# A change to a kernel

A Trainium2 kernel in Tile. Each change is traced through the code before it is run; then its result is given, and at the end why.

## The inputs

From the reference program:

~~~python
D_MODEL = 2048
BATCH = 1
SEQ = 256
DEPTH = 2
N_META = 16
BLOCK = 128
FRONT_PAD = (-N_META) % BLOCK
N_A_LAYERS = DEPTH // 2
N_B_LAYERS = DEPTH - N_A_LAYERS
RWKV_HEAD = 64
RWKV_HEADS = D_MODEL // RWKV_HEAD
LORA_DECAY = 96
LORA_ICLR = 96
LORA_VRES = 64
LORA_GATE = 256
SB_HEAD = 128
SB_HEADS = D_MODEL // SB_HEAD
D_FF = -(-8 * D_MODEL // (3 * 256)) * 256
RMS_EPS = 1e-6
GN_EPS = 64e-5
kernel_name = 'hybrid_rwkv7_stickbreaking_yoco'
_drawn_inputs = setup_inputs
def setup_inputs(seed: int = 0) -> dict:
    key = jax.random.key(seed)
    ks = iter(jax.random.split(key, 48))
    f32 = jnp.float32
    def nrm(shape, scale):
        return jax.random.normal(next(ks), shape, f32) * scale
    def unif(shape, lo, hi):
        return jax.random.uniform(next(ks), shape, f32, lo, hi)
    D, F, NA, NB = D_MODEL, D_FF, N_A_LAYERS, N_B_LAYERS
    d_in = D ** -0.5
    d_out = D ** -0.5 * (2 * DEPTH) ** -0.5
    return {
        'x': nrm((BATCH, SEQ, D), 1.0),
        'meta_tokens': nrm((N_META, D), 1.0),
        'mix_norm_g': 1.0 + nrm((DEPTH, D), 0.02),
        'ffn_norm_g': 1.0 + nrm((DEPTH, D), 0.02),
        'ffn_w_gate': nrm((DEPTH, D, F), d_in),
        'ffn_w_up': nrm((DEPTH, D, F), d_in),
        'ffn_w_down': nrm((DEPTH, F, D), F ** -0.5 * (2 * DEPTH) ** -0.5),
        'rwkv_mu': unif((NA, 6, D), 0.0, 1.0),
        'rwkv_w_r': nrm((NA, D, D), d_in),
        'rwkv_w_k': nrm((NA, D, D), d_in),
        'rwkv_w_v': nrm((NA, D, D), d_in),
        'rwkv_w_o': nrm((NA, D, D), d_out),
        'rwkv_dec_w0': unif((NA, D), -6.0, -1.0),
        'rwkv_dec_w1': nrm((NA, D, LORA_DECAY), d_in),
        'rwkv_dec_w2': nrm((NA, LORA_DECAY, D), 0.1 * LORA_DECAY ** -0.5),
        'rwkv_a_w0': nrm((NA, D), 0.1),
        'rwkv_a_w1': nrm((NA, D, LORA_ICLR), d_in),
        'rwkv_a_w2': nrm((NA, LORA_ICLR, D), 0.1 * LORA_ICLR ** -0.5),
        'rwkv_g_w1': nrm((NA, D, LORA_GATE), d_in),
        'rwkv_g_w2': nrm((NA, LORA_GATE, D), LORA_GATE ** -0.5),
        'rwkv_k_k': 0.85 + nrm((NA, D), 0.02),
        'rwkv_k_a': 1.0 + nrm((NA, D), 0.02),
        'rwkv_r_k': nrm((NA, RWKV_HEADS, RWKV_HEAD), 0.1),
        'rwkv_gn_w': 1.0 + nrm((NA, D), 0.02),
        'rwkv_gn_b': nrm((NA, D), 0.02),
        'rwkv_v_w0': 1.0 + nrm((NA - 1, D), 0.1),
        'rwkv_v_w1': nrm((NA - 1, D, LORA_VRES), d_in),
        'rwkv_v_w2': nrm((NA - 1, LORA_VRES, D), 0.1 * LORA_VRES ** -0.5),
        'kv_norm_g': 1.0 + nrm((D,), 0.02),
        'sb_w_k': nrm((D, D), d_in),
        'sb_w_v': nrm((D, D), d_in),
        'sb_k_gain': 1.0 + nrm((SB_HEAD,), 0.02),
        'sb_w_q': nrm((NB, D, D), d_in),
        'sb_q_gain': 1.0 + nrm((NB, SB_HEAD), 0.02),
        'sb_w_o': nrm((NB, D, D), d_out),
    }
def setup_inputs(seed=0):
    import zlib
    import numpy as np
    out = dict(_drawn_inputs(seed))
    spreads = {}
    factors = {'mix_norm_g': 5.106,
     'ffn_norm_g': 40.744,
     'rwkv_dec_w1': 64.0,
     'rwkv_dec_w2': 64.0,
     'rwkv_a_w0': 4.422,
     'rwkv_a_w1': 4.77,
     'rwkv_a_w2': 4.758,
     'rwkv_k_k': 200.0,
     'rwkv_k_a': 8.0,
     'rwkv_gn_w': 200.0,
     'rwkv_gn_b': 200.0,
     'kv_norm_g': 200.0,
     'sb_k_gain': 200.0,
     'sb_q_gain': 200.0,
     'rwkv_dec_w0': 3.689}
    for name, (base, spread) in spreads.items():
        noise = np.random.default_rng([zlib.crc32(name.encode()), seed]).standard_normal(out[name].shape)
        drawn = base * np.exp(spread * noise) if base else spread * noise
        out[name] = jnp.asarray(drawn.astype(out[name].dtype))
    for name, factor in factors.items():
        out[name] = (out[name] * factor).astype(out[name].dtype)
    return out
~~~

## The kernel

This version passes the check below. Parts that the changes do not touch are left out, as marked.

~~~python
import math
from contextlib import ExitStack
import numpy as np
import concourse.bacc as bacc
import concourse.bass as bass
import concourse.tile as tile
from concourse import mybir
from concourse.bass_utils import run_bass_kernel_spmd
F32 = mybir.dt.float32
F32R = mybir.dt.float32r
AF = mybir.ActivationFunctionType
ALU = mybir.AluOpType
PSUM = bass.MemoryType.PSUM
D = 2048
NK = D // 128
META = 16
SEQ = 256
T = META + SEQ
F = 5632
NQ = 4
FB = F // 128 // NQ
HD = 64
C = 64
NCH = 4
RMS_EPS = 1e-6
GN_EPS = 64e-5
DEC_C = -math.exp(-0.5)
VEC = ["mu0", "mu1", "mu2", "mu3", "mu4", "mu5", "dec_w0", "a_w0", "k_k", "k_a", "r_k",
# ... lines 29 to 40 stand in the diff
    def put(name, a):
        nonlocal pos
        a = np.asarray(a, np.float32).reshape(128, -1)
        CONST[name] = (pos, a.shape[1])
        cols.append(a)
        pos += a.shape[1]
    p = np.arange(128)
    i64 = np.arange(64)
    blk = (p[:, None] // 64 == p[None, :] // 64).astype(np.float32)
    put("onesD", np.full((128, 128), 1.0 / D))
    put("ones", np.ones((128, 128)))
    put("ones128", np.full((128, 128), 1.0 / 128))
    put("ident", np.eye(128))
    put("blk", blk)
    put("blk64", blk / 64)
    put("cen", np.eye(128) - blk / 64)
    put("tri", (p[:, None] > p[None, :]))
    pi = p[:, None] % 64
    eye64 = (pi == i64[None, :])
# ... lines 60 to 69 stand in the diff
    sel = np.zeros((128, 62))
    sel[:64, 30] = 1
    sel[64:, 31] = 1
    put("sel", sel)
    q = np.arange(SEQ) + META
    a0 = p[:, None] < q[None, :]
    a1 = (128 + p[:, None]) < q[None, 112:]
    k2 = 144 + p[:, None]
    a2 = (k2 >= 256) & (k2 < q[None, 240:])
    amask = np.concatenate([a0, a1, a2], 1)
    put("nmask", -amask.astype(np.float32))
    reset = np.ones(T)
    reset[0] = 0
    reset[META::C] = 0
    put("reset", np.tile(reset, (128, 1)))
    return np.ascontiguousarray(np.concatenate(cols, 1))
CONST_ARR = _consts()
NCONST = CONST_ARR.shape[1]
class Builder:
# ... lines 89 to 94 left out
    def dump(self, name, kt, ap):
        if name in self.dbg:
            n = ap.shape[1]
            self.nc.sync.dma_start(self.dbg[name][kt * 128:kt * 128 + ap.shape[0], :n], ap)
    def cst(self, name):
        o, n = CONST[name]
        return self.consts[:, o:o + n]
    def vec(self, name, k):
        if name in VEC:
            i = VEC.index(name) * NK + k
            return self.vecs[:, i:i + 1]
        i = self.dvec[name] + k
        return self.dv[:, i:i + 1]
    def weights(self, src, nk, m):
        nc = self.nc
        raw = self.wraw.tile([128, nk * m], F32, name="raw", tag="raw")
        nc.sync.dma_start(raw, src)
        out = []
        step = max(1, 512 // m)
        for k0 in range(0, nk, step):
            k1 = min(nk, k0 + step)
            n = (k1 - k0) * m
            hi = self.whl.tile([128, n], F32R, name="whi", tag="whi")
            lo = self.whl.tile([128, n], F32R, name="wlo", tag="wlo")
            s = slice(k0 * m, k1 * m)
            nc.scalar.copy(hi, raw[:, s])
            nc.vector.tensor_tensor(lo, raw[:, s], hi.bitcast(F32), ALU.subtract)
            for k in range(k1 - k0):
                out.append((hi[:, k * m:(k + 1) * m], lo[:, k * m:(k + 1) * m]))
        return out
    def mm3(self, out, w, acts, n0, n1):
        nc = self.nc
        nk = len(w)
        for k in range(nk):
            wh, wl = w[k]
            xh, xl = acts[k]
            nc.tensor.matmul(out, wh, xh[:, n0:n1], start=k == 0, stop=False)
            nc.tensor.matmul(out, wh, xl[:, n0:n1], start=False, stop=False)
            nc.tensor.matmul(out, wl, xh[:, n0:n1], start=False, stop=k == nk - 1)
    def proj(self, src, acts, nk=NK, m=128, n0=0, n1=T):
        w = self.weights(src, nk, m)
        ps = self.pmm.tile([128, 512], F32, name="mm", tag="mm")
# ... lines 137 to 139 left out
    def proj_steps(self, src, acts, n0=0, step=None):
        nc = self.nc
        step = step or PSTEP
        w = self.weights(src, NK, 128)
        ps = self.pmm.tile([128, 512], F32, name="mm", tag="mm")
        out = ps[:, :T - n0]
        for k in range(NK):
            wh, wl = w[k]
            xh, xl = acts[k]
            xh, xl = xh[:, n0:], xl[:, n0:]
            nc.tensor.matmul(out, wh, xh, start=k == 0, stop=False)
            nc.tensor.matmul(out, wh, xl, start=False, stop=False)
            nc.tensor.matmul(out, wl, xh, start=False, stop=k == NK - 1)
            if k % step == step - 1:
                yield 1
        return out
    def split(self, src, pool, tag):
        nc = self.nc
        n = src.shape[1]
        hi = pool.tile([128, T], F32R, name="hi", tag=tag)
        lo = pool.tile([128, T], F32R, name="lo", tag=tag)
        nc.scalar.copy(hi[:, :n], src)
        nc.vector.tensor_tensor(lo[:, :n], src, hi[:, :n].bitcast(F32), ALU.subtract)
        return hi, lo
    def split_gain(self, src, g, n0):
        nc = self.nc
        hi = self.xs.tile([128, T], F32R, name="hi", tag="xs")
        lo = self.xs.tile([128, T], F32R, name="lo", tag="xs")
        nc.scalar.activation(hi[:, n0:], src[:, n0:], AF.Copy, scale=g)
        nc.vector.scalar_tensor_tensor(lo[:, n0:], src[:, n0:], g, hi[:, n0:].bitcast(F32),
                                       ALU.mult, ALU.subtract)
        return hi, lo
    def build(self):
        tc, nc = self.tc, self.nc
        with ExitStack() as ctx:
            cp = ctx.enter_context(tc.tile_pool(name="cp", bufs=1))
            self.xs = ctx.enter_context(tc.tile_pool(name="xs", bufs=64))
# ... lines 177 to 183 stand in the diff
            nc.scalar.dma_start(self.consts, self.a["consts"])
            self.dvec = {"hdw0": 0, "ha0": NK, "hka": 2 * NK, "oka": 3 * NK}
            self.dv = cp.tile([128, 4 * NK + 4], F32, name="dv")
            b = 4 * NK
            nc.vector.memset(self.dv[:, b:b + 1], RMS_EPS)
            nc.vector.memset(self.dv[:, b + 1:b + 2], GN_EPS)
            nc.vector.memset(self.dv[:, b + 2:b + 3], 1.0)
            self.eps = self.dv[:, b:b + 1]
            self.gneps = self.dv[:, b + 1:b + 2]
            self.one = self.dv[:, b + 2:b + 3]
# ... lines 194 to 203 stand in the diff
            self.qgain = self.dv[:, b + 3:b + 4]
            nc.vector.tensor_scalar(self.qgain, self.vecs[:, nv + 1:nv + 2], 128.0 ** -0.5, None,
                                    ALU.mult)
            self.rstd_p = ctx.enter_context(tc.tile_pool(name="rstd", bufs=1))
            self.time_mix()
            if self.stop == "tm":
                return
            with ExitStack() as c2:
                self.kr = c2.enter_context(tc.tile_pool(name="kr", bufs=32))
                self.hp = c2.enter_context(tc.tile_pool(name="hp", bufs=NK))
                self.tp = c2.enter_context(tc.tile_pool(name="tp", bufs=3))
                self.acc = c2.enter_context(tc.tile_pool(name="acc", bufs=2))
                self.wo_first()
                if self.stop == "h1":
                    return
                self.ffn(0, 0)
                if self.stop == "h2":
                    return
                self.attention()
                if self.stop == "h3":
                    return
                self.ffn(1, META)
    def time_mix(self):
        tc, nc, a = self.tc, self.nc, self.a
        hid = self.tc.tile_pool(name="hid", bufs=1)
        self.hid_ctx = ExitStack()
        hid = self.hid_ctx.enter_context(hid)
        self.kp = self.hid_ctx.enter_context(tc.tile_pool(name="kp", bufs=NK))
        with ExitStack() as ctx:
            ph = ctx.enter_context(tc.tile_pool(name="ph", bufs=1))
            pt = ctx.enter_context(tc.tile_pool(name="pt", bufs=3))
            hn = [ph.tile([128, T + 1], F32, name=f"hn{k}", tag=f"hn{k}") for k in range(NK)]
            xx = [ph.tile([128, T], F32, name=f"xx{k}", tag=f"xx{k}") for k in range(NK)]
            ss = self.psc.tile([128, 512], F32, name="ss", tag="sc")
            for k in range(NK):
                nc.sync.dma_start(xx[k], a["xT"][:, k, :])
            for k in range(NK):
                sq = pt.tile([128, T], F32, name="sq", tag="tmp")
                nc.scalar.activation(sq, xx[k], AF.Square)
                nc.tensor.matmul(ss[:, :T], self.cst("onesD"), sq, start=k == 0, stop=k == NK - 1)
            rstd = self.rstd_of(ss[:, :T])
            for k in range(NK):
                nc.vector.memset(hn[k][:, 0:1], 0.0)
                nc.vector.scalar_tensor_tensor(hn[k][:, 1:], xx[k], self.vec("g_mix0", k), rstd,
                                               ALU.mult, ALU.mult)
                nc.vector.tensor_tensor(xx[k], hn[k][:, :T], hn[k][:, 1:], ALU.subtract)
                self.dump("hn", k, hn[k][:, 1:])
            def mix(i):
                out = []
                for k in range(NK):
                    x = pt.tile([128, T], F32, name="xi", tag="tmp")
                    nc.vector.scalar_tensor_tensor(x, xx[k], self.vec(f"mu{i}", k), hn[k][:, 1:],
                                                   ALU.mult, ALU.add)
                    out.append(self.split(x, self.xs, "xs"))
                return out
            xk = mix(2)
            kq = self.psc.tile([32, 512], F32, name="kq", tag="sc")
            self.k = []
            for m in range(NK):
                ps = self.proj(a["w_k"][m], xk)
                kt = self.kp.tile([128, T], F32, name="kt", tag="kp")
                nc.scalar.copy(kt, ps)
                self.dump("k", m, kt)
                self.k.append(kt)
                s2 = pt.tile([128, T], F32, name="s2", tag="tmp")
                nc.scalar.activation(s2, kt, AF.Square, scale=self.vec("k_k", m))
                o, _ = CONST["sel"]
                nc.tensor.matmul(kq[:, :T], self.consts[:, o + 30 - 2 * m:o + 62 - 2 * m], s2,
                                 start=m == 0, stop=m == NK - 1)
# ... lines 273 to 276 left out
            nc.scalar.activation(t2, t, AF.Sqrt)
            nc.vector.reciprocal(self.rk, t2)
# ... lines 279 to 282 left out
            nc.scalar.activation(self.hw, ps, AF.Tanh)
            xa = mix(4)
            ps = self.proj(a["a_w1"], xa, m=96)
            self.ha = hid.tile([96, T], F32, name="ha")
            nc.scalar.copy(self.ha, ps)
            xg = mix(5)
            self.hg = []
            for j in range(2):
                ps = self.proj(a["g_w1"][j], xg)
                g = hid.tile([128, T], F32, name=f"hg{j}", tag=f"hg{j}")
                nc.scalar.activation(g, ps, AF.Tanh, scale=0.5)
                nc.vector.tensor_scalar(g, g, 0.5, 0.5, ALU.mult, ALU.add)
                self.hg.append(g)
            self.xr = mix(0)
            self.xv = mix(3)
        self.o = []
# ... lines 299 to 304 stand in the diff
    def interleave(self, make, stride):
        gens = []
        tick = 0
        p = 0
        while gens or p < NK:
            if p < NK and tick >= p * stride:
                gens.append(make(p))
                p += 1
# ... lines 313 to 316 left out
    def rstd_of(self, ms):
        nc = self.nc
        r = self.rstd_p.tile([128, T], F32, name="rstd", tag="rstd")
        n = ms.shape[1]
        t = self.rstd_p.tile([128, T], F32, name="rstdt", tag="rstdt")
        nc.scalar.activation(t[:, :n], ms, AF.Sqrt, bias=self.eps)
        nc.vector.reciprocal(r[:, :n], t[:, :n])
        self.newton(r[:, :n], ms, RMS_EPS, t[:, :n])
        return r[:, :n]
    def newton(self, r, x, eps, t):
        V = self.nc.vector
        V.tensor_tensor(t, r, r, ALU.mult)
        V.scalar_tensor_tensor(t, x, eps, t, ALU.add, ALU.mult)
        V.tensor_scalar(t, t, -0.5, 1.5, ALU.mult, ALU.add)
        V.tensor_tensor(r, r, t, ALU.mult)
    def pair(self, p, sp):
        nc, a = self.nc, self.a
        V = nc.vector
        A = nc.scalar
# ... lines 336 to 346 stand in the diff
        zw = self.pmm.tile([128, 512], F32, name="zw", tag="mm")
        PE.matmul(zw[:, :T], w2[:96, 0:128], self.hw, start=True, stop=True)
        L = t272("L")
        ld = t272("ld")
# ... lines 351 to 376 stand in the diff
                      self.cst("ident")[:32, 2 * p:2 * p + 2].unsqueeze(2).to_broadcast([32, 2, 64]))
        PE.matmul(rn[:, :T], sel, self.rk, start=True, stop=True)
        kk = t272("kk")
# ... lines 380 to 557 stand in the diff
        yield 1
        gp = bank("gp")
        PE.matmul(gp[:, :T], w2[:, 256:384], self.hg[0], start=True, stop=False)
        PE.matmul(gp[:, :T], w2[:, 384:512], self.hg[1], start=False, stop=True)
        o = self.kp.tile([128, T], F32, name="o", tag="kp")
        V.tensor_tensor(o, y, gp[:, :T], ALU.mult)
        self.dump("o", p, o)
        self.o.append(o)
    def finish_h(self, k, n0, first, gains):
        nc = self.nc
        h = self.h[k]
        sq = self.tp.tile([128, T], F32, name="sq", tag="tmp")
        nc.scalar.activation(sq[:, n0:], h[:, n0:], AF.Square)
        if first:
            self.sqacc = self.acc.tile([128, T], F32, name="sqacc", tag="sqacc")
            nc.vector.tensor_copy(self.sqacc[:, n0:], sq[:, n0:])
        else:
            nc.vector.tensor_tensor(self.sqacc[:, n0:], self.sqacc[:, n0:], sq[:, n0:], ALU.add)
        return [self.split_gain(h, self.vec(g, k), n0) for g in gains]
    def norm_rstd(self, n0):
        nc = self.nc
        ms = self.psc.tile([128, 512], F32, name="ms", tag="sc")
        nc.tensor.matmul(ms[:, :T - n0], self.cst("onesD"), self.sqacc[:, n0:], start=True, stop=True)
        return self.rstd_of(ms[:, :T - n0])
    def wo_first(self):
# ... lines 583 to 585 left out
        for m in range(NK):
# ... lines 587 to 589 left out
            nc.vector.tensor_tensor(h, h, ps, ALU.add)
            self.dump("h1", m, h)
            self.h.append(h)
            acts.append(self.finish_h(m, 0, m == 0, ["g_ffn0"])[0])
        self.hx = acts
        self.rs = self.norm_rstd(0)
    def ffn(self, layer, n0):
# ... lines 597 to 601 left out
        hx, rs = self.hx, self.rs
        for q in range(NQ):
            acts = []
            for j in range(FB):
                gp = self.proj(a[f"w_gate{layer}"][q * FB + j], hx, n0=n0)
                t = self.tp.tile([128, T], F32, name="t", tag="tmp")
                nc.vector.tensor_tensor(t[:, :n], gp, rs, ALU.mult)
# ... lines 609 to 612 left out
                nc.vector.tensor_tensor(u[:, :n], up, rs, ALU.mult)
                nc.vector.tensor_tensor(s[:, :n], s[:, :n], u[:, :n], ALU.mult)
                acts.append(self.split(s[:, :n], self.kr, "kr"))
            for m in range(NK):
                ps = self.proj(a[f"w_down{layer}"][q, m], acts, nk=FB, n1=n)
                h = self.h[m]
                nc.vector.tensor_tensor(h[:, n0:], h[:, n0:], ps, ALU.add)
                if q == NQ - 1:
                    if layer == 0:
                        self.dump("h2", m, h)
                        r = self.finish_h(m, 0, m == 0, gains)
                        self.hx2.append(r[0])
                        self.hx3.append(r[1])
                    else:
                        nc.sync.dma_start(a["outT"][m * 128:(m + 1) * 128, :], h[:, n0:])
        if layer == 0:
            self.rs = self.norm_rstd(0)
    def head_norm(self, x, n, gain, out):
        nc = self.nc
        sq = self.at.tile([128, T], F32, name="hsq", tag="hsq")
        nc.scalar.activation(sq[:, :n], x, AF.Square)
        ms = self.psc.tile([128, 512], F32, name="hms", tag="sc")
# ... lines 635 to 645 left out
    def attention(self):
        tc, nc, a = self.tc, self.nc, self.a
        rs = self.rs
        with ExitStack() as ctx:
            self.pre = tc.keep_in_program_order(
                nc.scalar.preload_act_table_set("natural_log_exp_and_others"))
            self.at = at = ctx.enter_context(tc.tile_pool(name="at", bufs=2))
# ... lines 653 to 679 left out
    def attn_head(self, m, K, Vv, rs, os):
        nc, a, at = self.nc, self.a, self.at
        PE, V, A = nc.tensor, nc.vector, nc.scalar
# ... lines 683 to 688 left out
        tb = self.psc.tile([128, 512], F32, name="tbv", tag="sc")
# ... lines 690 to 698 left out
        for c0, c1, q0, k0 in parts:
# ... lines 700 to 703 left out
        A.activation(e, e, AF.Exp, scale=-1.0)
        A.activation(e, e, AF.Ln, bias=self.one)
# ... lines 706 to 736 left out
def prepare(i):
# ... lines 738 to 743 left out
    vs.update(dec_w0=f("rwkv_dec_w0")[0], a_w0=f("rwkv_a_w0")[0], k_k=f("rwkv_k_k")[0],
              k_a=f("rwkv_k_a")[0], r_k=f("rwkv_r_k")[0].reshape(-1), gn_w=f("rwkv_gn_w")[0],
# ... lines 746 to 758 left out
    l2 = np.zeros((NK, 128, 512), np.float32)
# ... lines 760 to 779 left out
~~~

## The check

Each version is built for the chip and then run in the instruction-level simulator with its race detector on. The run must end, and the outputs must be finite and agree with the reference within bounds. A version can fail by a data race, a semaphore race, a deadlock, NaN or inf, wrong values, a read of memory that it has not written, or a refusal by the build. The simulator fills memory that was never written with NaN and refuses most reads of bytes that still belong to an earlier tile. Tile gives a tile its slot at its first write; tiles of one tag take their slots in the order in which the code first writes them, while other ready work may be reordered; a deadlock over slots is found when the kernel is built.

## Change 1, to the kernel above

~~~diff
--- before.py
+++ after.py
@@ -29,12 +29,17 @@
        "gn_w", "gn_b", "g_mix0", "g_ffn0", "g_kv", "g_mix1", "g_ffn1"]
 NV = len(VEC) * NK + 2
 CONST = {}
-MMB = 3
-STRIDE = 30
+ALIAS = {"sq": "Mp", "rs2": "Rh", "y": "Ah"}
+NSA = 2
+FRONT = {"rn", "vc", "bonus", "ba", "bb", "z0", "b00", "b01"}
+TAIL = {"wa", "rm0", "rm1", "sb", "yp", "vb", "gp"}
+WAIT1 = 3
+WAIT2 = 6
+STRIDE = 1000
 PSTEP = 2
 ASTRIDE = 4
 ASTEP = 4
-BUFS = {n: 2 for n in "AR B bv E Fk An Tt Tn Ys pe".split()}
+BUFS = {n: 2 for n in "ARV BK AR0 bv G An Tt pe X BV0 WV0".split()}
 def _consts():
     cols = []
     pos = 0
@@ -60,10 +65,16 @@
     put("eye64", eye64)
     strict = pi < i64[None, :]
     incl = pi <= i64[None, :]
-    put("m_reg", np.concatenate([strict, incl], 1))
-    s0 = (pi < META) & (i64[None, :] < META)
-    put("m_c0", np.concatenate([strict & s0, incl & s0], 1))
-    for s in (1, 2, 4, 8, 16, 32):
+    put("mask3", np.concatenate([incl, strict, incl], 1))
+    i16 = np.arange(META)
+    m0 = np.zeros((128, 2, META))
+    for h in (0, 64):
+        for r in (0, 32):
+            m0[h + r:h + r + META, 0] = i16[:, None] < i16[None, :]
+            m0[h + r:h + r + META, 1] = i16[:, None] <= i16[None, :]
+    put("m_c0", m0)
+    put("eye16", np.tile(np.eye(16).reshape(1, -1), (128, 1)))
+    for s in (16, 32):
         m = ((pi // (2 * s) == i64[None, :] // (2 * s)) & ((pi // s) % 2 == 0)
              & ((i64[None, :] // s) % 2 == 1))
         put(f"lv{s}", m)
@@ -177,7 +188,8 @@
             self.wraw = ctx.enter_context(tc.tile_pool(name="wraw", bufs=2))
             self.whl = ctx.enter_context(tc.tile_pool(name="whl", bufs=6))
             self.pmm = ctx.enter_context(tc.tile_pool(name="pmm", bufs=4, space=PSUM))
-            self.psc = ctx.enter_context(tc.tile_pool(name="psc", bufs=4, space=PSUM))
+            self.psc = ctx.enter_context(tc.tile_pool(name="psc", bufs=NSA, space=PSUM))
+            self.psd = ctx.enter_context(tc.tile_pool(name="psd", bufs=4 - NSA, space=PSUM))
             self.consts = cp.tile([128, NCONST], F32, name="consts")
             self.vecs = cp.tile([128, NV], F32, name="vecs")
             nc.scalar.dma_start(self.vecs, self.a["vecs"])
@@ -194,10 +206,10 @@
             def v16(name):
                 i = VEC.index(name) * NK
                 return self.vecs[:, i:i + NK]
-            for dst, src in (("hdw0", "dec_w0"), ("ha0", "a_w0"), ("hka", "k_a")):
+            for dst, src in (("hdw0", "dec_w0"), ("ha0", "a_w0")):
                 o = self.dvec[dst]
                 nc.vector.tensor_scalar(self.dv[:, o:o + NK], v16(src), 0.5, None, ALU.mult)
-            nc.vector.tensor_scalar(self.dv[:, 3 * NK:4 * NK], v16("k_a"), -0.5, 1.0,
+            nc.vector.tensor_scalar(self.dv[:, 3 * NK:4 * NK], v16("k_a"), -1.0, 1.0,
                                     ALU.mult, ALU.add)
             nv = len(VEC) * NK
             self.kgain = self.vecs[:, nv:nv + 1]
@@ -299,6 +311,22 @@
         with ExitStack() as ctx:
             sp = ctx.enter_context(tc.tile_pool(name="sp", bufs=1))
             self.l2 = ctx.enter_context(tc.tile_pool(name="l2", bufs=2))
+            self.dram = ctx.enter_context(tc.tile_pool(name="dr", bufs=2, space=bass.MemoryType.DRAM))
+            self.dq = nc.scalar
+            self.static = []
+            self.s2 = []
+            zero = sp.tile([128, 5, 65], F32, name="zero", tag="P")
+            nc.gpsimd.memset(zero, 0.0)
+            for i in range(2):
+                st = {}
+                for n, w in (("B0", 64), ("V0", 64), ("SC0", 128)):
+                    st[n] = sp.tile([128, w], F32, name=f"{n}_{i}", tag=f"{n}_{i}")
+                    nc.gpsimd.memset(st[n], 0.0)
+                self.static.append(st)
+                z = self.dram.tile([10, 65, 64], F32, name=f"s2_{i}", tag=f"s2_{i}", bufs=1)
+                self.dq.dma_start(z.rearrange("s i t -> (s i t)").rearrange("(p x) -> p x", p=128),
+                                  zero.rearrange("p a t -> p (a t)"))
+                self.s2.append(z)
             self.interleave(lambda p: self.pair(p, sp), STRIDE)
         self.o = [self.split(o, self.xs, "xs") for o in self.o]
         self.hid_ctx.close()
@@ -336,11 +364,19 @@
         PE = nc.tensor
         hs = (slice(0, 64), slice(64, 128))
         def t272(name, n=T):
-            return sp.tile([128, n], F32, name=name, tag=name, bufs=BUFS.get(name, 1))
+            tag = ALIAS.get(name, name)
+            return sp.tile([128, n], F32, name=name, tag=tag, bufs=BUFS.get(tag, 1))
         def big(name, *shape):
             return sp.tile([128, *shape], F32, name=name, tag=name, bufs=BUFS.get(name, 1))
         def bank(name):
+            if name in FRONT:
+                return self.pmm.tile([128, 512], F32, name=name, tag="mm")
+            if name in TAIL:
+                return self.psd.tile([128, 512], F32, name=name, tag="sd")
             return self.psc.tile([128, 512], F32, name=name, tag="sc")
+        def c4(ap):
+            return ap[:, META:].rearrange("p (q r t) -> p q r t", q=2, r=2)
+        st = self.static[p % 2]
         kt = self.k[p]
         w2 = self.l2.tile([128, 512], F32, name="w2", tag="w2")
         nc.sync.dma_start(w2, a["lora2"][p])
@@ -351,26 +387,32 @@
         A.activation(ld, zw[:, :T], AF.Tanh, bias=self.vec("hdw0", p), scale=0.5)
         V.tensor_scalar(ld, ld, 0.5 * DEC_C, 0.5 * DEC_C, ALU.mult, ALU.add)
         V.tensor_tensor_scan(L, self.cst("reset"), ld, 0.0, ALU.mult, ALU.add)
+        yield 1
+        za = self.pmm.tile([128, 512], F32, name="za", tag="mm")
+        PE.matmul(za[:, :T], w2[:96, 128:256], self.ha, start=True, stop=True)
+        ta = t272("ta")
+        A.activation(ta, za[:, :T], AF.Tanh, bias=self.vec("ha0", p), scale=0.5)
         P = t272("P", 17 + 65 * NCH)
         Pc = P[:, 17:].rearrange("p (c t) -> p c t", t=65)
+        P4 = P[:, 17:].rearrange("p (q r t) -> p q r t", q=2, r=2)
         V.memset(P[:, 0:1], 1.0)
         V.memset(Pc[:, :, 0:1], 1.0)
         A.activation(P[:, 1:17], L[:, :META], AF.Exp)
+        A.activation(Pc[:, :, 1:], L[:, META:].rearrange("p (c t) -> p c t", t=C), AF.Exp)
         pe = big("pe", 4)
-        A.activation(Pc[:, :, 1:], L[:, META:].rearrange("p (c t) -> p c t", t=C), AF.Exp)
         V.tensor_copy(pe[:, 0:1], P[:, 16:17])
         V.tensor_copy(pe[:, 1:4], Pc[:, 0:3, 64])
         Q = t272("Q")
         A.activation(Q, L, AF.Exp, scale=-1.0)
-        yield 1
-        za = self.pmm.tile([128, 512], F32, name="za", tag="mm")
-        PE.matmul(za[:, :T], w2[:96, 128:256], self.ha, start=True, stop=True)
-        ta = t272("ta")
-        A.activation(ta, za[:, :T], AF.Tanh, bias=self.vec("ha0", p), scale=0.5)
+        V.tensor_scalar(ta, ta, 0.5, 0.5, ALU.mult, ALU.add)
         k2 = t272("k2")
-        V.tensor_scalar(k2, ta, self.vec("hka", p), self.vec("oka", p), ALU.mult, ALU.add)
+        V.tensor_scalar(k2, ta, self.vec("k_a", p), self.vec("oka", p), ALU.mult, ALU.add)
         V.tensor_tensor(k2, k2, kt, ALU.mult)
         yield 1
+        vp = yield from self.proj_steps(a["w_v"][p], self.xv)
+        v = t272("v")
+        A.copy(v, vp)
+        self.dump("v", p, v)
         rn = bank("rn")
         sel = sp.tile([32, 128], F32, name="sel", tag="sel")
         V.tensor_copy(sel.rearrange("p (h f) -> p h f", h=2),
@@ -380,178 +422,225 @@
         V.scalar_tensor_tensor(kk, kt, self.vec("k_k", p), rn[:, :T], ALU.mult, ALU.mult)
         self.dump("kk", p, kk)
         self.dump("k2", p, k2)
-        AR = big("AR", 2, T)
-        B = big("B", 2, T)
-        V.scalar_tensor_tensor(AR[:, 0, :META], kk[:, :META], -1.0, P[:, :META], ALU.mult, ALU.mult)
-        V.scalar_tensor_tensor(AR[:, 0, META:].rearrange("p (c t) -> p c t", t=C),
-                               kk[:, META:].rearrange("p (c t) -> p c t", t=C), -1.0,
+        ARV = big("ARV", 4, 3, 64)
+        BK = big("BK", 4, 2, 64)
+        AR0 = big("AR0", 2, META)
+        B0, V0, SC0 = st["B0"], st["V0"], st["SC0"]
+        def par(tile, first, second):
+            n = tile.shape[2]
+            f = tile.rearrange("p c s t -> p (c s) t")
+            f = f.rearrange("p (q x) t -> p q x t", q=2)
+            step = n + second - first
+            if step == n:
+                return f.rearrange("p q (r x) t -> p q r x t", r=2)[:, :, :, first]
+            return f[:, :, first:n + second + 1:step]
+        V.scalar_tensor_tensor(AR0[:, 0], kk[:, :META], -1.0, P[:, :META], ALU.mult, ALU.mult)
+        V.scalar_tensor_tensor(ARV[:, :, 1], kk[:, META:].rearrange("p (c t) -> p c t", t=C), -1.0,
                                Pc[:, :, :C], ALU.mult, ALU.mult)
-        V.scalar_tensor_tensor(kk, ta, 1.0, kk, ALU.add, ALU.mult)
-        V.scalar_tensor_tensor(B[:, 0], kk, 0.5, Q, ALU.mult, ALU.mult)
-        V.tensor_tensor(B[:, 1], k2, Q, ALU.mult)
+        V.tensor_tensor(kk, ta, kk, ALU.mult)
+        V.tensor_tensor(B0[:, 0:META], kk[:, :META], Q[:, :META], ALU.mult)
+        V.tensor_tensor(par(BK, 0, 1), c4(kk), c4(Q), ALU.mult)
+        V.tensor_tensor(B0[:, 32:32 + META], k2[:, :META], Q[:, :META], ALU.mult)
+        V.tensor_tensor(par(BK, 1, 0), c4(k2), c4(Q), ALU.mult)
+        vc = bank("vc")
+        PE.matmul(vc[:, :T], self.cst("cen"), v, start=True, stop=True)
+        A.copy(V0[:, 32:32 + META], vc[:, :META])
+        A.copy(par(ARV, 2, 0), c4(vc[:, :T]))
         yield 1
         rp = yield from self.proj_steps(a["w_r"][p], self.xr)
         rs = t272("rs")
         A.copy(rs, rp)
-        V.tensor_tensor(AR[:, 1, :META], rs[:, :META], P[:, 1:17], ALU.mult)
-        V.tensor_tensor(AR[:, 1, META:].rearrange("p (c t) -> p c t", t=C),
-                        rs[:, META:].rearrange("p (c t) -> p c t", t=C), Pc[:, :, 1:], ALU.mult)
+        V.tensor_tensor(AR0[:, 1], rs[:, :META], P[:, 1:17], ALU.mult)
+        V.tensor_tensor(par(ARV, 0, 2), c4(rs), P4[:, :, :, 1:], ALU.mult)
         V.scalar_tensor_tensor(rs, rs, self.vec("r_k", p), k2, ALU.mult, ALU.mult)
-        yield 1
-        vp = yield from self.proj_steps(a["w_v"][p], self.xv)
-        v = t272("v")
-        A.copy(v, vp)
         yield 1
         bp = bank("bonus")
         PE.matmul(bp[:, :T], self.cst("blk"), rs, start=True, stop=True)
         bv = t272("bv")
         V.tensor_tensor(bv, v, bp[:, :T], ALU.mult)
         V.tensor_scalar(bv, bv, self.vec("gn_b", p), None, ALU.add)
-        self.dump("v", p, v)
-        off = [0] + [META + C * j for j in range(NCH)]
-        def cs(c):
-            return slice(off[c], off[c] + C)
-        yield 1
-        E = big("E", 5, 3, 64)
-        Fk = big("Fk", 5, 2, 64)
-        An = big("An", 5, 64)
-        b0 = bank("b0")
-        for c in range(5):
-            for h in hs:
-                PE.matmul(b0[h, c * 64:c * 64 + 64], AR[h, 0, cs(c)], B[h, 0, cs(c)],
+        yield 1
+        G = big("G", 2, 4, 3, 64)
+        sb0 = [bank("ba"), bank("bb")]
+        order = [(c, (c + i) % 2) for i in (1, 0) for c in range(1, 5)]
+        for c, h in order:
+            q, r = (c - 1) // 2, (c - 1) % 2
+            u = (r * 2 + q) * 128
+            PE.matmul(sb0[h][:, u:u + 128], BK[hs[h], c - 1].rearrange("p s t -> p (s t)"),
+                      ARV[hs[h], c - 1, r:r + 2].rearrange("p s t -> p (s t)"), start=True, stop=True)
+        m3 = self.cst("mask3")
+        for h in range(2):
+            for r in range(2):
+                m = m3[:, r * 64:r * 64 + 128].unsqueeze(1).to_broadcast([128, 2, 128])
+                V.tensor_tensor(G[:, r, h * 2:h * 2 + 2, 1 - r:3 - r].rearrange("p a s t -> p a (s t)"),
+                                sb0[h][:, r * 256:r * 256 + 256].rearrange("p (a x) -> p a x", a=2),
+                                m, ALU.mult)
+        yield 1
+        z0 = bank("z0")
+        for h in hs:
+            PE.matmul(z0[h, 0:32], B0[h], AR0[h].rearrange("p s t -> p (s t)"), start=True, stop=True)
+        for h in hs:
+            PE.matmul(z0[h, 64:128], B0[h], self.cst("eye64")[h], start=True, stop=True)
+        for h in hs:
+            PE.matmul(z0[h, 128:192], V0[h], self.cst("eye64")[h], start=True, stop=True)
+        V.tensor_tensor(SC0.rearrange("p (s x) -> p s x", s=2)[:, :, 0:META],
+                        z0[:, 0:32].rearrange("p (s t) -> p s t", s=2),
+                        self.cst("m_c0").rearrange("p (s t) -> p s t", s=2), ALU.mult)
+        BV0 = big("BV0", 128)
+        A.copy(BV0, z0[:, 64:192])
+        s1 = self.dram.tile([10, 65, 64], F32, name="s1", tag="s1")
+        s2 = self.s2[p % 2]
+        def diag(t):
+            f = t.rearrange("s i t -> (s i t)").rearrange("(n x) -> n x", x=16 * 65)
+            return f[:, 0:1024].rearrange("n (i t) -> n i t", t=64)[:, :, 0:16]
+        for r in range(2):
+            self.dq.dma_start(s1.rearrange("(a r) i t -> r i a t", r=2)[r, 0:64, 0:4],
+                              G[hs[r], r, :, 2 - 2 * r])
+            self.dq.dma_start(s1[8 + r, 0:64], SC0[hs[r], 0:64])
+        As = sp.tile([40, 16, 16], F32, name="As", tag="As")
+        Ts = sp.tile([40, 16, 16], F32, name="Ts", tag="Ts")
+        Tm = sp.tile([40, 16, 16], F32, name="Tm", tag="Tm")
+        self.dq.dma_start(As, diag(s1))
+        yield 1
+        An = big("An", 4, 64)
+        b0 = [bank("b00"), bank("b01")]
+        for c, h in order:
+            q, r = (c - 1) // 2, (c - 1) % 2
+            PE.matmul(b0[h][hs[r], q * 64:(q + 1) * 64], ARV[hs[h], c - 1, 1], BK[hs[h], c - 1, r],
+                      start=True, stop=True)
+        for h in range(2):
+            A.copy(An[:, h * 2:h * 2 + 2].rearrange("p c t -> p (c t)"), b0[h][:, :128])
+        for _ in range(WAIT1):
+            yield 1
+        V.tensor_tensor(Ts.rearrange("p i t -> p (i t)"), As.rearrange("p i t -> p (i t)"),
+                        self.cst("eye16")[:40], ALU.add)
+        for i in range(1, 15):
+            n = 15 - i
+            V.tensor_tensor(Tm[:, 0:i, 0:n], Ts[:, 0:i, i:i + 1].to_broadcast([40, i, n]),
+                            As[:, i:i + 1, i + 1:].to_broadcast([40, i, n]), ALU.mult)
+            V.tensor_tensor(Ts[:, 0:i, i + 1:], Ts[:, 0:i, i + 1:], Tm[:, 0:i, 0:n], ALU.add)
+        self.dq.dma_start(diag(s2), Ts)
+        Tt = big("Tt", 5, 64)
+        for r in range(2):
+            self.dq.dma_start(Tt[hs[r]], s2.rearrange("(a r) i t -> r i a t", r=2)[r, 0:64])
+        X = big("X", 4, 2, 2, 64)
+        tb = bank("tb")
+        for r in range(2):
+            for q in range(2):
+                u = (r * 2 + q) * 128
+                PE.transpose(tb[:, u:u + 128], BK[:, q * 2 + r].rearrange("p s t -> p (s t)"),
+                             self.cst("ident"))
+        for r in range(2):
+            A.copy(G[:, r, :, 2 * r].rearrange("p (h q) t -> p h q t", h=2),
+                   tb[:, r * 256:r * 256 + 256].rearrange("p (q h t) -> p h q t", q=2, h=2))
+        yield 1
+        tv = bank("tv")
+        for r in range(2):
+            for q in range(2):
+                u = (r * 2 + q) * 128
+                x = ARV[:, q * 2 + r, 1 - r:3 - r]
+                PE.transpose(tv[:, u:u + 128], x.rearrange("p s t -> p (s t)"), self.cst("ident"))
+        A.copy(X[:, :, 0], tv.rearrange("p (c h t) -> p c h t", c=4, h=2))
+        yield 1
+        kv = bank("kv")
+        for h in range(2):
+            for c in range(1, 5):
+                q, r = (c - 1) // 2, (c - 1) % 2
+                PE.matmul(kv[hs[r], (h * 2 + q) * 64:(h * 2 + q + 1) * 64],
+                          G[hs[1 - r], r, h * 2 + q, 2 - 2 * r], X[hs[1 - r], r * 2 + q, 0, h],
                           start=True, stop=True)
-        A.copy(An.rearrange("p c t -> p (c t)"), b0[:, :320])
-        b3 = bank("b3")
-        for i in range(2):
-            for h in hs:
-                PE.matmul(b3[h, i * 128:i * 128 + 128], B[h, i, cs(0)], AR[h, :, cs(0)],
-                          start=True, stop=True)
-        yield 1
-        m0 = self.cst("m_c0").rearrange("p (s t) -> p s t", s=2)
-        mr = self.cst("m_reg").rearrange("p (s t) -> p s t", s=2)
-        V.tensor_tensor(E[:, 0, 0:2], b3[:, 0:128].rearrange("p (s t) -> p s t", s=2), m0, ALU.mult)
-        V.tensor_tensor(Fk[:, 0], b3[:, 128:256].rearrange("p (s t) -> p s t", s=2), m0, ALU.mult)
-        mrb = mr.unsqueeze(1).to_broadcast([128, NCH, 2, 64])
-        for i, dst in ((0, E), (1, Fk)):
-            yield 1
-            bb = bank(f"bs{i}")
-            for c in range(1, 5):
+        for h in hs:
+            PE.matmul(kv[h, 256:320], SC0[h, 0:64], BV0[h, 64:128], start=True, stop=True)
+        for r in range(2):
+            A.copy(X[hs[r], r * 2:r * 2 + 2, 1], kv[hs[r], 0:256].rearrange("p (h q t) -> p q h t", q=2, h=2))
+        KV0 = big("KV0", 64)
+        A.copy(KV0, kv[:, 256:320])
+        Tn = big("Tn", 4, 64)
+        Ys = big("Ys", 4, 64)
+        flat = "p c t -> p (c t)"
+        for s in (16, 32):
+            for _ in range(WAIT2 if s == 16 else 1):
+                yield 1
+            V.transpose(Tn.rearrange(flat), Tt[:, :4].rearrange(flat))
+            yb = bank("yb")
+            for i in range(4):
+                for r in hs:
+                    PE.matmul(yb[r, i * 64:i * 64 + 64], An[r, i], Tt[r, i], start=True, stop=True)
+            if s == 16:
                 for h in hs:
-                    PE.matmul(bb[h, (c - 1) * 128:c * 128], B[h, i, cs(c)], AR[h, :, cs(c)],
-                              start=True, stop=True)
-            V.tensor_tensor(dst[:, 1:5, 0:2], bb.rearrange("p (c s t) -> p c s t", c=4, s=2), mrb,
-                            ALU.mult)
-        yield 1
-        def bc(name):
-            return self.cst(name).unsqueeze(1).to_broadcast([128, 5, 64])
-        yield 1
-        Tt = big("Tt", 5, 64)
-        Tn = big("Tn", 5, 64)
-        Ys = big("Ys", 5, 64)
-        V.tensor_tensor(Tt, E[:, :, 0], bc("lv1"), ALU.mult)
-        V.tensor_tensor(Tt, Tt, bc("eye64"), ALU.add)
-        for s in (2, 4, 8, 16, 32):
-            c0 = 0 if s < META else 1
-            yield 1
-            V.transpose(Tn[:, c0:].rearrange("p c t -> p (c t)"), Tt[:, c0:].rearrange("p c t -> p (c t)"))
-            yb = bank("yb")
-            for c in range(c0, 5):
-                for h in hs:
-                    PE.matmul(yb[h, c * 64:c * 64 + 64], An[h, c], Tt[h, c], start=True, stop=True)
-            V.tensor_tensor(Ys[:, c0:], yb[:, c0 * 64:320].rearrange("p (c t) -> p c t", t=64),
-                            self.cst(f"lv{s}").unsqueeze(1).to_broadcast([128, 5 - c0, 64]), ALU.mult)
+                    PE.matmul(yb[h, 256:320], Tt[h, 4], KV0[h], start=True, stop=True)
+                WV0 = big("WV0", 64)
+                V.tensor_tensor(WV0, yb[:, 256:320], BV0[:, 64:128], ALU.add)
+            V.tensor_tensor(Ys, yb[:, :256].rearrange("p (c t) -> p c t", t=64),
+                            self.cst(f"lv{s}").unsqueeze(1).to_broadcast([128, 4, 64]), ALU.mult)
             yield 1
             zb = bank("zb")
-            for c in range(c0, 5):
-                for h in hs:
-                    PE.matmul(zb[h, c * 64:c * 64 + 64], Tn[h, c], Ys[h, c], start=True, stop=True)
-            V.tensor_tensor(Tt[:, c0:], Tt[:, c0:],
-                            zb[:, c0 * 64:320].rearrange("p (c t) -> p c t", t=64), ALU.add)
-        yield 1
-        X = big("X", 5, 2, 64)
-        Kt = big("Kt", 5, 64)
-        Vt = big("Vt", 5, 64)
-        eye = self.cst("eye64")
-        def tok(src, dst, c0):
-            tb = bank("tb")
-            for c in range(c0, 5):
-                for h in hs:
-                    PE.matmul(tb[h, c * 64:c * 64 + 64], src[h, cs(c)], eye[h], start=True, stop=True)
-            A.copy(dst, tb[:, c0 * 64:320].rearrange("p (c t) -> p c t", t=64))
-        tok(v, Vt, 0)
-        yield 1
-        tok(AR[:, 0], X[:, 1:, 0], 1)
-        yield 1
-        tok(B[:, 0], E[:, :, 2], 0)
-        yield 1
-        tok(B[:, 1], Kt, 0)
-        yield 1
-        kv = bank("kv")
-        for c in range(5):
-            for h in hs:
-                PE.matmul(kv[h, c * 64:c * 64 + 64], Fk[h, c, 0], Vt[h, c], start=True, stop=True)
-        A.copy(X[:, :, 1], kv[:, :320].rearrange("p (c t) -> p c t", t=64))
-        yield 1
-        W = big("W", 5, 2, 64)
+            for i in range(4):
+                for r in hs:
+                    PE.matmul(zb[r, i * 64:i * 64 + 64], Tn[r, i], Ys[r, i], start=True, stop=True)
+            V.tensor_tensor(Tt[:, :4], Tt[:, :4], zb[:, :256].rearrange("p (c t) -> p c t", t=64),
+                            ALU.add)
+        yield 1
         wa = bank("wa")
-        wb = bank("wb")
-        for h in hs:
-            PE.matmul(wb[h, 0:64], Tt[h, 0], X[h, 0, 1], start=True, stop=True)
-        A.copy(W[:, 0, 1], wb[:, 0:64])
-        for c in range(1, 5):
-            for h in hs:
-                PE.matmul(wa[h, (c - 1) * 128:c * 128], Tt[h, c], X[h, c], start=True, stop=True)
-        A.copy(W[:, 1:], wa.rearrange("p (c s t) -> p c s t", c=4, s=2))
+        for h in range(2):
+            for c in range(1, 5):
+                q, r = (c - 1) // 2, (c - 1) % 2
+                PE.matmul(wa[hs[r], (h * 2 + q) * 128:(h * 2 + q + 1) * 128], Tt[hs[r], h * 2 + q],
+                          X[hs[r], r * 2 + q, :, h], start=True, stop=True)
+        wa4 = wa.rearrange("p (h q s t) -> p q h s t", q=2, h=2, s=2)
+        Ah = big("Ah", 4, 64)
+        V.tensor_copy(Ah, wa.rearrange("p (a s t) -> p a s t", a=4, s=2)[:, :, 0])
+        for r in range(2):
+            A.copy(X[hs[r], r * 2:r * 2 + 2, 0], wa4[hs[r], :, :, 1])
         yield 1
         Rh = big("Rh", 4, 64)
         Mp = big("Mp", 4, 64)
-        rm = bank("rm")
-        for c in range(1, 5):
-            for h in hs:
-                PE.matmul(rm[h, (c - 1) * 128:c * 128], W[h, c, 0], E[h, c, 1:3], start=True, stop=True)
-        rm4 = rm.rearrange("p (c s t) -> p c s t", c=4, s=2)
-        V.tensor_tensor(Rh, rm4[:, :, 0], AR[:, 1, META:].rearrange("p (c t) -> p c t", t=C), ALU.add)
-        V.tensor_tensor(Mp, rm4[:, :, 1], self.cst("eye64").unsqueeze(1).to_broadcast([128, 4, 64]),
-                        ALU.add)
-        yield 1
+        rm = [bank("rm0"), bank("rm1")]
+        for c, h in [(1, 0), (2, 1), (3, 0), (4, 1), (1, 1), (2, 0), (3, 1), (4, 0)]:
+            q, r = (c - 1) // 2, (c - 1) % 2
+            PE.matmul(rm[r][hs[h], q * 128:q * 128 + 128], Ah[hs[r], h * 2 + q],
+                      G[hs[r], r, h * 2 + q, r:r + 2], start=True, stop=True)
+        for r in range(2):
+            x = rm[r][:, :256].rearrange("p (q s t) -> p q s t", q=2, s=2)
+            V.tensor_tensor(Rh.rearrange("p (q r) t -> p q r t", q=2)[:, :, r], x[:, :, 1 - r],
+                            ARV.rearrange("p (q r) s t -> p q r s t", q=2)[:, :, r, 2 * r], ALU.add)
+            V.tensor_tensor(Mp.rearrange("p (q r) t -> p q r t", q=2)[:, :, r], x[:, :, r],
+                            self.cst("eye64").unsqueeze(1).to_broadcast([128, 2, 64]), ALU.add)
         S = big("S", 5, 64)
         sb = bank("sb")
         for c in range(4):
-            n = META if c == 0 else C
+            yield 1
             o = sb[:, c * 64:c * 64 + 64]
             for i, h in enumerate(hs):
-                hk = slice(i * 64, i * 64 + n)
-                PE.matmul(o[h], E[hk, c, 2], W[hk, c, 1], start=True, stop=False)
-                PE.matmul(o[h], Kt[hk, c], Vt[hk, c], start=False, stop=c == 0)
-                if c:
+                if c == 0:
+                    PE.matmul(o[h], BV0[h, 0:64], WV0[h], start=True, stop=True)
+                else:
+                    q, r = (c - 1) // 2, (c - 1) % 2
+                    PE.matmul(o[h], G[:, r, i * 2 + q, 2 * r], X[:, r * 2 + q, 0, i],
+                              start=True, stop=False)
                     PE.matmul(o[h], Mp[h, c - 1], S[h, c], start=False, stop=True)
             A.activation(S[:, c + 1], o, AF.Copy, scale=pe[:, c:c + 1])
-            yield 1
         yield 1
         yp = bank("yp")
-        for c in range(5):
-            n = META if c == 0 else C
-            for h in hs:
-                o = yp[h, off[c]:off[c] + n]
-                PE.matmul(o, W[h, c, 1], E[h, c, 1, :n], start=True, stop=False)
-                PE.matmul(o, Vt[h, c], Fk[h, c, 1, :n], start=False, stop=c == 0)
-                if c:
-                    PE.matmul(o, S[h, c], Rh[h, c - 1], start=False, stop=True)
+        for h in hs:
+            PE.matmul(yp[h, 0:META], WV0[h], SC0[h, 64:64 + META], start=True, stop=True)
+        for c in range(1, 5):
+            for i, h in enumerate(hs):
+                o = yp[h, META + (c - 1) * C:META + c * C]
+                q, r = (c - 1) // 2, (c - 1) % 2
+                PE.matmul(o, X[:, r * 2 + q, 0, i], G[:, r, i * 2 + q, 1], start=True, stop=False)
+                PE.matmul(o, S[h, c], Rh[h, c - 1], start=False, stop=True)
         y = t272("y")
+        sq = t272("sq")
+        A.activation(sq, yp[:, :T], AF.Square)
         A.copy(y, yp[:, :T])
         self.dump("y", p, y)
-        yield 1
-        yc = bank("yc")
-        PE.matmul(yc[:, :T], self.cst("cen"), y, start=True, stop=True)
-        sq = t272("sq")
-        A.activation(sq, yc[:, :T], AF.Square)
-        A.copy(y, yc[:, :T])
         yield 1
         vb = bank("vb")
         PE.matmul(vb[:, :T], self.cst("blk64"), sq, start=True, stop=True)
         rs2 = t272("rs2")
-        A.activation(rs2, vb[:, :T], AF.Sqrt, bias=self.gneps)
-        V.reciprocal(rs2, rs2)
+        A.activation(rs2, vb[:, :T], AF.Ln, bias=self.gneps)
+        A.activation(rs2, rs2, AF.Exp, scale=-0.5)
         self.newton(rs2, vb[:, :T], GN_EPS, sq)
         V.tensor_tensor(y, y, rs2, ALU.mult)
         V.scalar_tensor_tensor(y, y, self.vec("gn_w", p), bv, ALU.mult, ALU.add)
~~~

### Trace

1. Hunks in order.
 - Constants: `MMB` goes; `ALIAS`, `NSA`, `FRONT`, `TAIL` and the waits come; `STRIDE` is 1000.
 - `_consts`: `mask3` (192 columns) and `eye16` (256) arrive, `m_c0` shrinks to 32; `m_reg` and lv1 to lv8 go.
 - PSUM: pmm 4, psc 2, psd 2 banks.
 - `dv`: `hka` is no longer written; `oka` becomes 1 - k_a.
 - time_mix: DRAM pool, static tiles B0, V0, SC0, two zeroed `s2` tiles.
 - pair: packed ARV, BK, G and X; 16x16 inverses through DRAM; V centred early; tail reshaped.

2. PSUM total and slots. 4 + 2 + 2 = 8 banks of 2 KiB, which fits. `STRIDE` 1000 exceeds one pair's yields (two projections give 8 each, the rest a few dozen), so pairs are written one after another. In the tail, wa and rm0 fill psd; rm1 waits for wa, whose readers (Ah, X copies) are written earlier. No cycle in slots.

3. Is SBUF exceeded? Per-partition bytes: xs 64x1088 = 69632; wraw 16384; whl 12x2048 = 24576; kp 17408; l2 4096; consts 2446x4 = 9784; vecs 1160; dv 272; rstd 2176; hid about 5x1088 = 5440. For sp, the words are ARV 1536, BK 1024, AR0 64, bv 544, G 3072, An 512, Tt 640, pe 8, X 2048, BV0 256, WV0 128, KV0 64, Tn and Ys 512, three aliased tags 816, S 320, statics 512, P 325, As/Ts/Tm 768, eight T-wide tiles 2176, sel 128: 15453 words, 61812 bytes. The sum is 212740, under about 208 KiB. Padding adds tens of bytes. It fits narrowly; the omitted lines could hold another tile, so this rests on what is visible.

4. `par` indices. For ARV, n = 3: (0,2) gives step 5, `0:6:5`, elements 0 and 5; (2,0) gives step 1, elements 2 and 3. Thus R is in slot 0 or 2, V in 2 or 0, A in 1. BK gives 0,3 and 1,2. B lies in slot r, K in 1-r. All twelve ARV slots are written before the transposes.

5. G. For r=0, ARV slots 0,1 (R, A) meet incl, strict and land in G slots 1,2; for r=1, A, R land in 0,1 under strict, incl. The transposed B/K go to slot 2r, the free one. `sb0[h]` takes row tile h only, so each bank sees one row tile.

6. DRAM blocks. One slot is 65x64 = 4160 = 4x1040, so block n starts on row and column 16b. The last block reads rows 48 to 63; row 64 of s1 is unwritten and unread. Slots 0 to 7 come from G and 8, 9 from SC0. s2 is zeroed by 128x325 = 41600 elements, so off-diagonal reads are defined.

7. The inverse loop: at i=1, row 0 adds T[0,1]·A[1,2:]; at i=7, seven rows by 8 columns; at i=14, fourteen rows by one column. T[a,i] is complete when used, so it is the right recurrence.

8. Chunk 0. B occupies rows 0-15, K and V rows 32-47; SC0 is masked in the same rows. `WV0` holds W in 0-15 and V in 32-47, because SC0 columns 16-63 remain zero. BV0^T·WV0 is B·W plus K·V. Unused rows are zero through the memsets.

9. Tail algebra. W overwrites A in `X[hs[r], ..., 0]`; V remains in the other half, matching G's B/K halves. The Rh and Mp selectors 1-r and r match `r:r+2`. V centred by `cen` makes y centred without yc; the bonus uses uncentred v. The aliases sq/Mp, y/Ah and rs2/Rh follow the last reads of Mp, Ah and Rh. ta = a gives a·k_a + 1 - k_a, equal to the old k2; `hka` has no reader.

10. Does each PSUM bank keep its row tiles apart? z0, yb, zb and wa feed output half x from row half x. b00/b01 and rm0/rm1 cross halves but have one bank per row tile. In sb and yp, 128-row matmuls share row groups with the 64-row ones that follow.

11. kv differs. The loop writes `kv[hs[r], ...]` from `G[hs[1-r], ...]`: row tile 64 to partitions 0-63 for r=0, row tile 0 to partitions 64-127 for r=1. First trip h=0,c=1: row 64, columns 0-63. Last two, h=1: c=3 is row 64 to partitions 0-63, columns 192-255; c=4 is row 0 to partitions 64-127. Then `PE.matmul(kv[h, 256:320], SC0[h, 0:64], BV0[h, 64:128]` with h=0 is row tile 0 to partitions 0-63, and h=1 row tile 64 to partitions 64-127. Same bank and quadrants as the loop, opposite row tiles.

12. Does anything order them? c=3 uses array rows 64-127, columns 0-63; c=4 uses rows 0-63, columns 64-127; SC0 h=0 uses rows 0-63, columns 0-63. None shares a sub-array with c=3. The Trainium skill's TensorE page has matmuls of distinct tiles overlapping with starts about 4 ns apart, completing in order but not spaced. Its PSUM page says different row tiles may not access one bank together and that software must synchronize; from four fp32 columns a collision was measured. Here N = 64. Disjoint columns do not help, since the collision is per bank and quadrant. Both instructions are on TensorE, with no reader of kv between them, so no wait separates them. Their inputs (G, X, SC0, BV0) were produced earlier and force no gap either.

13. Forecast: layouts, initialisation and algebra close. The one open fault is kv's bank, written by both row tiles into the same quadrants back to back, in every pair. A PSUM bank conflict is the expected failure; the residual doubt is whether the check sees these two writes overlap.

Verdict before the run: it fails with a data race (chance of passing: 42 in 100).

### Result

The version failed with a data race.

~~~text
PsumBankConflict: PSUM bank conflict (core 0): PE WRITE(kv_2588) and the earlier PE WRITE(kv_2588) both use PSUM bank 4, partitions 0-31, and nothing orders them: the earlier instruction is PE instruction #1131 and engine PE is only synchronized with PE instructions through #1124. PSUM collision: two Tensor Engine matmuls from different row tiles (stationary operands at SBUF partitions 64 and 0, tiling mode 64x64) write the same PSUM bank quadrant (partitions 0-63 and 0-63) without ordering. The PE array runs different row tiles of one tiling mode concurrently; on trn2 this is NRT error 1004 (PSUM_COLLISION) at 4 or more fp32 columns per matmul and silently wrong sums at 1-2 columns.
Prior Instruction I-2595 :  PE Matmult out=[dt.float32@kv_2588_set+192:[[512, 64], [1, 64]]] in=[dt.float32@X_2574_set+65856:[[1024, 64], [1, 64]], dt.float32@G_2494_set+99008:[[1536, 64], [1, 64]]] start_tensor_calc=True stop_tensor_calc=True tile_size=(64, 64) tile_position=(64, 0) 
Current Instruction I-2597 :  PE Matmult wait:S[Activation_49]>=259 out=[dt.float32@kv_2588_set+256:[[512, 64], [1, 64]]] in=[dt.float32@BV0_2517_set+64:[[128, 64], [1, 64]], dt.float32@SC0_0_2289_set:[[128, 64], [1, 64]]] start_tensor_calc=True stop_tensor_calc=True tile_size=(64, 64) tile_position=(0, 0) 
~~~

## Trying a fix

Steps 11 and 12 found this: I-2595 writes `kv` columns 192 up from row tile 64, and I-2597, the `SC0` product at column 256, writes the same partitions 0-63 of bank 4 from row tile 0. The `SC0` products need a PSUM tile of their own.

~~~diff
--- before.py
+++ after.py
@@ -550,10 +550,11 @@
                           G[hs[1 - r], r, h * 2 + q, 2 - 2 * r], X[hs[1 - r], r * 2 + q, 0, h],
                           start=True, stop=True)
+        kz = bank("kz")
         for h in hs:
-            PE.matmul(kv[h, 256:320], SC0[h, 0:64], BV0[h, 64:128], start=True, stop=True)
+            PE.matmul(kz[h, 0:64], SC0[h, 0:64], BV0[h, 64:128], start=True, stop=True)
         for r in range(2):
             A.copy(X[hs[r], r * 2:r * 2 + 2, 1], kv[hs[r], 0:256].rearrange("p (h q t) -> p q h t", q=2, h=2))
         KV0 = big("KV0", 64)
-        A.copy(KV0, kv[:, 256:320])
+        A.copy(KV0, kz[:, 0:64])
         Tn = big("Tn", 4, 64)
         Ys = big("Ys", 4, 64)
~~~

In `kv` each output half now comes only from the opposite row tile, and in `kz` only from its own, so no quadrant sees both. `kz` is the second live tile in the two-slot `psc`; `tv` is copied out before it and both new tiles before `yb`, so no deadlock over slots should follow. The tail, which this stop kept from running, and the numerical bounds remain the larger risk. Chance of passing: 82 in 100.

The patched version passed the check.

The run confirms that the separate bank removes the conflict and that the tail and numbers hold in the simulator; the patched version was not run on a chip. The patch cures the fault and adds no ordering instruction. It gives up some slack in `psc`: `kv` and `kz` now hold both slots, so `yb` waits for the copies out of one of them, where before it could take the slot that `kv` did not hold.

## Why change 1 failed

The deciding rule is on the Trainium skill's PSUM page: different row tiles may not access one PSUM bank at the same time, and software must order them. Before the change each `kv` block was computed from half h into half h, so each quadrant had one row tile. A chip can raise the collision where the two matmuls overlap in time: the page measured error 1004 at four or more columns; here there are 64.

The trace in hindsight. Steps 11 and 12 decided it, and named the very pair reported.

One detail in step 12 is false: "so no wait separates them". I-2597 carries `wait:S[Activation_49]>=259`; with that wait counted, the message still has PE synchronized only through #1124, so #1131 is not covered. The next sentence, that the inputs "force no gap either", is unproved: `A.copy(BV0, z0[:, 64:192])` writes BV0 on that engine, and the wait is most likely for it. The conclusion stands.

Recounted and holding: 15453 words and 212740 bytes in step 3, the strides in step 4, 4160 = 4·1040 in step 6, and the trips in step 7. Step 3's hid size and padding rested on left-out lines or a guess; since the simulator ran, the build accepted the space and slots. Step 13's doubt whether the check sees the overlap is settled. The patched version leaves the layouts and algebra of steps 4 to 9 as they were, and its outputs agreed with the reference within bounds.

To carry over. When a matmul is added to a PSUM bank already in use, list for every matmul in that bank its operands' start partition and its output quadrants. Two row tiles of one tiling mode in one quadrant of a bank need a wait that covers the earlier matmul or an explicit drain between them, or separate banks; disjoint columns do not help.
